# A change to a kernel

A Trainium2 kernel in raw Bass. Each change is traced through the code before it is run; then its result is given, and at the end why.

## The inputs

From the reference program:

~~~python
D_MODEL = 2048
BATCH = 1
SEQ = 256
DEPTH = 1
D_MIX = D_MODEL
D_POOL = D_MIX // 2
POOL_WINDOWS = (2, 4, 8, 16)
N_POOL_GROUPS = len(POOL_WINDOWS)
POOL_GROUP = D_POOL // N_POOL_GROUPS
D_ATTN = D_MIX - D_POOL
HEAD_DIM = 128
N_HEADS = D_ATTN // HEAD_DIM
IDX_HEADS = 16
IDX_DIM = 64
TOPK_MAX = 256
Q_BLOCK = 128
D_FF = 5632
CONV_WIDTH = 3
EPS = 1e-6
D_IN = D_POOL + 3 * D_ATTN + IDX_HEADS * IDX_DIM + IDX_DIM + IDX_HEADS
DEPTH_2 = 2
N_MIXERS = 2
N_FOX_LAYERS = (DEPTH_2 + 1) // 2
N_RET_LAYERS = DEPTH_2 // 2
FOX_HEAD_DIM = 128
FOX_HEADS = D_MODEL // FOX_HEAD_DIM
FOX_WIDTH = FOX_HEADS * FOX_HEAD_DIM
FOX_BLOCK = 128
FOX_IN_COLS = 4 * FOX_WIDTH + FOX_HEADS
RET_QK_DIM = 256
RET_HEADS = D_MODEL // RET_QK_DIM
RET_V_DIM = 2 * RET_QK_DIM
RET_QK_WIDTH = RET_HEADS * RET_QK_DIM
RET_V_WIDTH = RET_HEADS * RET_V_DIM
RET_CHUNK = 128
RET_IN_COLS = 2 * RET_QK_WIDTH + 2 * RET_V_WIDTH
ROPE_BASE = 10000.0
LN_EPS = 1e-5
GN_EPS = 1e-6
QK_EPS = 1e-6
def setup_inputs(seed=0):
    out = dict(first_inputs(seed))
    for name, value in second_inputs(seed + 1).items():
        if name != "x":
            out[name + "_2"] = value
    return out
def setup_inputs(seed=0):
    import zlib
    import numpy as np
    out = dict(_drawn_inputs(seed))
    spreads = {}
    factors = {'pool_scale': 4.675,
     'q_norm_g': 8.0,
     'k_norm_g': 8.0,
     'ffn_norm_g': 4.061,
     'conv_b': 8.0,
     'fox_b_f_2': 3.858,
     'fox_q_gain_2': 8.0,
     'fox_k_gain_2': 8.0}
    for name, (base, spread) in spreads.items():
        noise = np.random.default_rng([zlib.crc32(name.encode()), seed]).standard_normal(out[name].shape)
        drawn = base * np.exp(spread * noise) if base else spread * noise
        out[name] = jnp.asarray(drawn.astype(out[name].dtype))
    for name, factor in factors.items():
        out[name] = (out[name] * factor).astype(out[name].dtype)
    return out
~~~

## The kernel

This version passes the check below. Parts that the changes do not touch are left out, as marked.

~~~python
import numpy as np
import concourse.bass as bass
from concourse import mybir
from contextlib import ExitStack
F32 = mybir.dt.float32
F32R = mybir.dt.float32r
ALU = mybir.AluOpType
ACT = mybir.ActivationFunctionType
AX = mybir.AxisListType.X
P = 128
S = 256
TOK = S // P
D = 2048
KT = D // P
COL = 512
KC = 2
CH = KT // KC
NOUT = D // COL
HD = 128
# ... lines 20 to 30 left out
C_Q, C_K, C_V, C_QI, C_KI = 1024, 2048, 3072, 4096, 5120
NARROW = IDX_DIM + IDX_HEADS
NARROW_K = 8
D_FF = 5632
PAIRS = D_FF // COL
FOX_HEADS = 16
GROUP = 4
FOX_GROUPS = FOX_HEADS // GROUP
RET_HEADS, RET_QK, RET_V = 8, 256, 512
RET_PAIR = 2
RET_GROUPS = RET_HEADS // RET_PAIR
ALPHA = (2.0 * 2) ** 0.25
RAW = 4
SPLIT = 4
LEAD = SPLIT - 1
STRIDE, TAIL_STRIDE = 5, 3
# ... lines 47 to 52 stand in the diff
FOX_IN, FOX_OUT = 4 * CH, NOUT * 2
RET_IN, RET_OUT = 6 * CH, NOUT * 4
FFN_0 = L1_CHUNKS
FOX_0 = FFN_0 + PAIRS * (FFN_IN + FFN_OUT)
# ... lines 57 to 63 stand in the diff
        self.base, self.per, self.i = base, per, i
# ... lines 65 to 67 left out
    def plus(self, k):
        return Count(self.base + k, self.per, self.i)
# ... lines 70 to 73 left out
def constants():
    pen = np.zeros((P, 3 * P), np.float32)
# ... lines 76 to 87 left out
    rot = np.stack([np.cos(ang), np.sin(ang)]).astype(np.float32)
    rot = rot.reshape(2, TOK, P, P).transpose(2, 0, 1, 3)
# ... lines 90 to 93 left out
    return {
        "ident": np.eye(P, dtype=np.float32),
        "causal": pen,
        "poolband": np.ascontiguousarray(packed.reshape(P, -1), dtype=np.float32),
# ... lines 98 to 106 stand in the diff
        def sb(name, shape, dt=F32):
            return ctx.enter_context(nc.sbuf_tensor(name, shape, dt))
        def sem(name):
            return ctx.enter_context(nc.semaphore(name))
# ... lines 111 to 113 left out
        x_hi = sb("x_hi", [P, KT, S], F32R)
        x_lo = sb("x_lo", [P, KT, S], F32R)
        y_hi = sb("y_hi", [P, 8, S], F32R)
        y_lo = sb("y_lo", [P, 8, S], F32R)
        res = sb("res", [P, TOK, D])
        z = sb("z", [P, 6, TOK, COL])
        squares_out = z[:, 0:4, :, :].rearrange("p b t c -> p (b t c)").rearrange("p (t d) -> p t d", t=TOK)
        qk = sb("qk", [P, TOK, 8, HD])
# ... lines 122 to 130 left out
        pen = sb("pen", [P, 3 * P])
        top8 = sb("top8", [P, 2, 8])
        w_idx = sb("w_idx", [P, TOK, IDX_HEADS])
        ident = sb("ident_sb", [P, P])
        causal = sb("causal_sb", [P, 3 * P])
        ones = sb("ones", [P, P])
        rot = sb("rot", [P, 2, TOK, P])
        cols = sb("cols", [P, 4, P])
        gains = sb("gains", [P, 80])
# ... lines 140 to 142 left out
        rstd = sb("rstd", [P, 16])
# ... lines 144 to 154 left out
        mv = sb("mv", [P, TOK, 2])
        spare = z[:, 4:6, :, :].rearrange("p b t c -> p (b t c)")
        rows = spare[:, 0:4 * P].rearrange("p (r c) -> p r c", r=4)
# ... lines 158 to 171 left out
        up = part(0, 2, 2, S + 2)
        cg, cg2, cg3 = part(1032, 2, 2, S), part(2056, 2, 2, S), part(3080, 2, 2, S)
        th, act_t, act_r = part(4104, 2, S), part(4616, 2, S), part(5128, 2, S)
        gbc = part(0, 2, D)
        rp = arena[:, 4096:6144]
        acc = [[ctx.enter_context(nc.psum_tensor(f"acc{b}{t}", [P, COL], F32)) for t in range(TOK)]
# ... lines 178 to 188 stand in the diff
        xt_mm, xt_hi, xt_lo = sem("xt_mm"), sem("xt_hi"), sem("xt_lo")
        vec_mm, vec_sb = sem("vec_mm"), sem("vec_sb")
        dve = sem("dve_chain")
        dve_n = [0]
        idx_mm, idx_sb = sem("idx_mm"), sem("idx_sb")
# ... lines 194 to 201 stand in the diff
            "f_abs", "f_exp", "f_log", "f_lf", "f_mm", "f_sb"))
        want, got, added, pc = sem("power_want"), sem("power_got"), sem("power_added"), sem("power_const")
        W_RET = 4 + FOX_GROUPS + 1
        class Att:
            def __init__(self, p):
                self.normed = sem(p + "normed")
# ... lines 208 to 216 left out
        att, fox = Att("att_"), Att("fox_")
        r_rot, r_gated, r_tanh = sem("r_rot"), sem("r_gated"), sem("r_tanh")
        r_chain, r_rot_chain, fox_norm = sem("r_chain"), sem("r_rot_chain"), sem("fox_norm")
        dec_full, ln_full = sem("dec_full"), sem("ln_full")
        r_qk_mm, r_qk_sb, r_s_mm, r_st, r_o_mm = (sem("r_" + n) for n in ("qk_mm", "qk_sb", "s_mm", "st", "o_mm"))
        r_t, r_y, r_y_mm, r_hi, r_lo = (sem("r_" + n) for n in ("t", "y", "y_mm", "hi", "lo"))
        u_mm, u_aff, u_c1, u_conv, u_tanh, u_r, u_act, u_hi, u_lo = (sem("u_" + n) for n in (
            "mm", "aff", "c1", "conv", "tanh", "r", "act", "hi", "lo"))
        def tiles(w):
            return w.rearrange("(k p) c -> p k c", p=P)
        w_in_v, w_out_v, w_up_v, w_down_v = tiles(w_in), tiles(w_out), tiles(w_up), tiles(w_down)
        fox_in_v, fox_out_v = tiles(fox_w_in[0]), tiles(fox_w_out[0])
        ret_in_v, ret_out_v = tiles(ret_w_in[0]), tiles(ret_w_out[0])
        def block_out(eng, blk):
            eng.wait_ge(drained[blk.base % 2], blk.plus(2).over(2).at())
        def all_out(eng, blk):
            eng.wait_ge(drained[0], blk.plus(1).over(2).at())
            eng.wait_ge(drained[1], blk.over(2).at())
        block = ctx.enter_context(nc.Block())
        @block.sync
        def _(sp):
            def chunk(g, src, kk=KC, n=COL):
                if g.base >= RAW or g.i is not None:
                    sp.wait_ge(lo_done, g.at(1 - RAW))
# ... lines 241 to 248 stand in the diff
                for n in range(NOUT):
                    for c in range(kt // KC):
# ... lines 251 to 260 stand in the diff
            g = in_block(g, w_in_v, COL)
# ... lines 262 to 275 left out
            ffn_in(g, 0)
# ... lines 277 to 283 stand in the diff
                g = in_block(g, fox_in_v, b * D)
# ... lines 285 to 300 left out
            with sp.Fori(1, RET_GROUPS) as i:
# ... lines 302 to 311 stand in the diff
                pool.dma_start(dst, src).then_inc(s, 16)
# ... lines 313 to 332 left out
            load(pw, pool_w.rearrange("g (t p) d -> p (g t) d", p=P), c_full)
# ... lines 334 to 342 stand in the diff
            load(kiT[64:128, :], kiT[0:64, :], ki_full)
# ... lines 344 to 358 left out
            with pool.Fori(1, RET_GROUPS) as i:
                for h in range(RET_PAIR):
                    var_power(Count(W_RET - 2 + h, 2, i), GN_EPS)
# ... lines 362 to 367 stand in the diff
                return nc.tensor.matmul(o, l, r, start=start, stop=stop)
            def chunk(g, b, lhs_hi, lhs_lo, k0, first, last, kk=KC, n=COL):
# ... lines 370 to 382 left out
            def in_block(g, blk, step, slot, n=COL, kk=KC, build=None, hook=True):
                par = blk.base % 2
                if blk.plus(-1).some():
                    pe.wait_ge(drained[par], blk.over(2).at())
                for c in range(KT // kk):
                    if build is not None:
                        pe.wait_ge(xt_lo, 8 * build + c + 1)
                    chunk(g.plus(c), par, x_hi, x_lo, c * kk, c == 0, c == KT // kk - 1, kk, n)
                    if build is not None and c + 4 < 8:
                        xt(build, c + 4)
                    step(slot + c)
            def out_slot(g, blk, y0, kt, s, y=(y_hi, y_lo)):
                per = kt // KC
                nb, c = s // per, s % per
                par = (blk.base + nb) % 2
                if c == 0:
                    pe.wait_ge(drained[par], blk.plus(nb).over(2).at())
                chunk(g.plus(s), par, *y, y0 + c * KC, c == 0, c == per - 1)
            def out_blocks(g, blk, y0, kt, step, slot, y=(y_hi, y_lo)):
                for s in range(NOUT * kt // KC):
                    out_slot(g, blk, y0, kt, s, y)
                    step(slot + s)
# ... lines 405 to 410 stand in the diff
                        done = nc.tensor.transpose(M[j % 4][:, c:c + P],
                                                   res[:, t, (2 * j + k) * P:(2 * j + k + 1) * P], ident[:])
                done.then_inc(xt_mm, 1)
# ... lines 414 to 419 stand in the diff
                o = acc[par][0][:, 0:S]
                for c in range(KT // kk):
# ... lines 422 to 429 left out
                    done.then_inc(used, 1)
# ... lines 431 to 438 stand in the diff
# ... lines 439 to 456 left out
                elif what == "PT":
# ... lines 458 to 460 left out
                    for c in range(3):
# ... lines 462 to 467 stand in the diff
# ... lines 468 to 477 left out
            def att_slots(A, n, group, forget, blk0, stride=STRIDE):
                def step(s):
                    for h in range(GROUP):
# ... lines 481 to 487 stand in the diff
                    elif HALF_AT <= s < HALF_AT + 4:
                        if s == HALF_AT:
                            pe.wait_ge(lo[0], lo[1] - 2)
# ... lines 491 to 506 stand in the diff
# ... lines 507 to 566 left out
            for b in range(3):
# ... lines 568 to 586 stand in the diff
# ... lines 587 to 592 left out
                        for a in range(2):
                            for t in range(TOK):
                                c = a * S + t * P
# ... lines 596 to 609 stand in the diff
                in_block(g.plus(8), blk.plus(1), step, 8)
                pe.wait_ge(u_lo, pair.at(1, 4))
                out_blocks(g.plus(16), blk.plus(2), 0, 4,
                           ffn_slots(Count(PAIRS - 1), blk.plus(2)) if last else none, 0)
# ... lines 614 to 621 stand in the diff
                    pe.wait_ge(xt_lo, 24)
                    for t in range(TOK):
# ... lines 624 to 631 stand in the diff
                in_block(Count(FOX_0 + 1 + 8 * b), Count(FOX_B + 1 + b), forget, 8 * b)
            per = FOX_IN + FOX_OUT
            def fox_group(i):
# ... lines 635 to 642 left out
                pe.wait_ge(fox.y_lo, n.at(4))
                if not last:
# ... lines 645 to 651 stand in the diff
            def ret_step(what, n, h, group, blk0):
                if what == "T":
                    if h == 0:
                        all_out(pe, blk0)
                    pe.wait_ge(r_rot, group.at(1))
# ... lines 657 to 688 left out
            def ret_slots(n, group, blk0, stride=RET_STRIDE):
                def step(s):
                    for h in range(RET_PAIR):
# ... lines 692 to 698 stand in the diff
                in_block(Count(RET_0 + 8 * b), Count(RET_B + b), none, 8 * b)
            per = RET_IN + RET_OUT
            def ret_group(i):
# ... lines 702 to 709 left out
                pe.wait_ge(r_lo, n.at(2))
# ... lines 711 to 713 left out
                out_blocks(g.plus(48), blk.plus(6), 0, 8, step, 0)
# ... lines 715 to 722 stand in the diff
                return nc.scalar.activation(o, i_, f, **kw)
            def split(g, k):
                g = g.plus(k)
                if g.i is None and g.base >= TOTAL:
                    return
                act.wait_ge(raw_full[g.base % RAW], g.over(RAW).at(1, 16))
                if g.plus(1 - SPLIT).some():
                    act.wait_ge(used, g.at(1 - SPLIT))
                a_(w_hi[:, g.base % SPLIT, :], raw[:, g.base % RAW, :], ACT.Copy).then_inc(hi_done, 1)
# ... lines 732 to 755 left out
            def first_block(phase, g):
                for j in range(4):
                    xt_out(phase, j)
                for s in range(CH):
                    split(g, s + LEAD)
                    if s + 4 < 8:
# ... lines 762 to 767 stand in the diff
            def slots(g, n, step, s0=0):
                for s in range(s0, s0 + n):
                    split(g, s - s0 + LEAD)
                    step(s)
# ... lines 772 to 793 left out
            def att_slots(A, n, gq, gk, y0, half, stride=STRIDE):
                def step(s):
                    for h in range(GROUP):
                        m, r = n.plus(h), s - stride * h
                        if r in (0, 2, 3):
                            att_step(A, {0: "E", 2: "P", 3: "C"}[r], m, gq, gk)
                        elif r == 5:
                            act.wait_ge(A.y_mm, m.at(1))
                            a_(y_hi[:, y0 + h, :], M[3][:, 0:S], ACT.Copy, scale=half).then_inc(A.y_hi, 1)
                return step
            def att_tail(g, step):
                for s in range(TAIL):
                    if s < 8:
                        split(g, s + LEAD)
                    elif HALF_AT <= s < HALF_AT + 4:
                        split(g, s - HALF_AT + 8 + LEAD)
                    step(s)
# ... lines 811 to 828 stand in the diff
            def spread(s):
                if s == 11:
                    act.wait_ge(rbc_mm, 1)
                    a_(rbc, M[0][:, 0:S], ACT.Copy).then_inc(rbc_sb, 1)
# ... lines 833 to 866 left out
# ... lines 867 to 873 stand in the diff
            slots(Count(82), 8, step, 8)
            drain(Count(90), Count(17), 1, rms=True)
# ... lines 876 to 885 stand in the diff
# ... lines 886 to 928 left out
            with act.Fori(1, PAIRS - 1) as i:
# ... lines 930 to 937 stand in the diff
            def forget(s):
                if s == 9:
                    block_out(act, Count(FOX_B + 1))
                    a_(fT[:, 1, :], fT[:, 0, :], ACT.Abs).then_inc(f_abs, 1)
# ... lines 942 to 1021 left out
            with act.Fori(1, RET_GROUPS - 1) as i:
# ... lines 1023 to 1028 stand in the diff
            def link(ins):
                dve_n[0] += 1
                ins.then_inc(dve, 1)
                v.wait_ge(dve, dve_n[0])
            class Chain:
                def __init__(self, s, n, per):
                    self.s, self.n, self.per, self.k = s, n, per, 0
                def link(self, ins):
                    self.k += 1
                    ins.then_inc(self.s, 1)
                    v.wait_ge(self.s, self.n.at(0, self.per) + self.k)
            def split(g, k):
                g = g.plus(k)
                if g.i is None and g.base >= TOTAL:
                    return
                v.wait_ge(hi_done, g.at(1))
                a = g.base % SPLIT
                V.tensor_tensor(w_lo[:, a, :], raw[:, g.base % RAW, :], w_hi[:, a, :], ALU.subtract)\
                    .then_inc(lo_done, 1)
            def add_out(g, blk, nb):
                par = blk.base % 2
                v.wait_ge(used, g.at())
                v.wait_ge(drained[par], blk.over(2).at())
                v.wait_ge(drained[1 - par], blk.plus(1).over(2).at())
                for t in range(TOK):
                    c = slice(nb * COL, (nb + 1) * COL)
                    done = V.tensor_tensor(res[:, t, c], acc[par][t][:], res[:, t, c], ALU.add)
                done.then_inc(drained[par], 1)
            def out_slots(g, blk, kt, step=lambda s: None, s0=0, after=lambda nb: None):
                for nb in range(NOUT):
                    for c in range(kt // KC):
                        s = nb * (kt // KC) + c
                        split(g, s + LEAD)
                        step(s0 + s)
                    add_out(g.plus((nb + 1) * (kt // KC)), blk.plus(nb), nb)
                    after(nb)
# ... lines 1065 to 1074 left out
            def xt_out(phase, j):
# ... lines 1076 to 1083 left out
                if phase >= 2:
                    V.tensor_tensor(xl.rearrange("p k s -> p (k s)"), M[j % 4][:] if phase == 2 else tq[:, j % 2, :],
                                    xh.rearrange("p k s -> p (k s)"), ALU.subtract).then_inc(xt_lo, 1)
                    return
                c = (G_ATT, G_FFN)[phase] + 2 * j
                for k in range(2):
                    done = V.scalar_tensor_tensor(xl[:, k, :], M[j % 4][:, k * S:(k + 1) * S],
# ... lines 1091 to 1097 stand in the diff
                    if s + 4 < 8:
                        xt_out(phase, s + 4)
                if phase < 2:
                    v.wait_ge(ssq_done, phase + 1)
                    V.tensor_scalar(ssq[:, 0:TOK], ssq[:, 0:TOK], 1.0 / D, None, ALU.mult).then_inc(want, 1)
            def slots(g, n, step=lambda s: None, s0=0):
                for s in range(s0, s0 + n):
                    split(g, s - s0 + LEAD)
                    step(s)
# ... lines 1107 to 1141 left out
            def att_slots(A, n, y0, forget, head0, mask, stride=STRIDE):
                def one(h, r):
# ... lines 1144 to 1180 left out
                    elif r == 5:
                        v.wait_ge(A.y_hi, m.at(1))
                        V.scalar_tensor_tensor(y_lo[:, y0 + h, :], M[3][:, 0:S], 0.5 if forget else 1.0,
                                               y_hi[:, y0 + h, :], ALU.mult, ALU.subtract).then_inc(A.y_lo, 1)
                def step(s):
# ... lines 1186 to 1192 stand in the diff
                    elif HALF_AT <= s < HALF_AT + 4:
                        split(g, s - HALF_AT + 8 + LEAD)
                    step(s)
                    if s < 8 and s % 2 == 1:
                        add_out(g.plus(s + 1), blk.plus(s // 2), s // 2)
# ... lines 1198 to 1207 stand in the diff
            link(V.memset(small[:], 0.0))
            for k in range(LEAD):
                split(Count(0), k)
            v.wait_ge(vec_sb, 1)
# ... lines 1212 to 1260 left out
            def pool_step(s):
                topk(s)
                if 8 <= s < 16:
                    t = s - 8
                    v.wait_ge(py_hi, t + 1)
# ... lines 1266 to 1290 stand in the diff
                    return Count(pair.base * 4 + f, pair.per * 4, pair.i)
# ... lines 1292 to 1330 left out
            with v.Fori(1, PAIRS - 1) as i:
# ... lines 1332 to 1339 stand in the diff
            for t in range(TOK):
# ... lines 1341 to 1343 left out
            v.wait_ge(used, FOX_0 + 9)
# ... lines 1345 to 1378 left out
            def stats_after(first):
                def after(nb):
                    blk = Count(first + nb)
                    block_out(v, blk)
# ... lines 1383 to 1419 stand in the diff
                        v.wait_ge(r_rot, group.at(1))
# ... lines 1421 to 1491 left out
            last = RET_B + 10 * RET_GROUPS - 4
            out_slots(Count(TOTAL - RET_OUT), Count(last), 8, after=stats_after(last))
# ... lines 1494 to 1509 stand in the diff
    nc = bacc.Bacc("TRN2", target_bir_lowering=False, num_devices=1)
# ... lines 1511 to 1516 stand in the diff
# ... lines 1517 to 1520 left out
~~~

## The check

Each version is built for the chip and then run in the instruction-level simulator with its race detector on. The run must end, and the outputs must be finite and agree with the reference within bounds. A version can fail by a data race, a semaphore race, a deadlock, NaN or inf, wrong values, a read of memory that it has not written, or a refusal by the build. The simulator fills memory that was never written with NaN and refuses most reads of bytes that still belong to an earlier tile.

## Change 1, to the kernel above

~~~diff
--- before.py
+++ after.py
@@ -47,6 +47,7 @@
 TAIL = 3 * TAIL_STRIDE + 6
 HALF_AT = 9
 RET_STRIDE, RET_TAIL_STRIDE = 10, 8
+OUT_PARTS = ((1, 0), (1, D // 2), (0, 0), (0, D // 2))
 L1_CHUNKS = 16 + 2 + 16 + 24 + 16 + 24 + 8 + 8
 L1_BLOCKS = 2 + 1 + 2 + 3 + 8 + 3 + 4 + 8
 FFN_IN, FFN_OUT = 2 * CH, NOUT * 2
@@ -57,7 +58,7 @@
 RET_0 = FOX_0 + 1 + FOX_GROUPS * (FOX_IN + FOX_OUT)
 TOTAL = RET_0 + RET_GROUPS * (RET_IN + RET_OUT)
 FFN_B = L1_BLOCKS
-FOX_B = FFN_B + PAIRS * 6
+FOX_B = FFN_B + PAIRS * 6 + 4
 RET_B = FOX_B + 1 + FOX_GROUPS * 8 + 4
 class Count:
     def __init__(self, base, per=0, i=None):
@@ -98,9 +99,8 @@
         "rotary": np.ascontiguousarray(rot.reshape(P, -1), dtype=np.float32),
         "decay": np.ascontiguousarray(dec.reshape(P, -1), dtype=np.float32),
     }
-def mixers_kernel(nc, x, attn_norm_g, w_in, pool_w, pool_scale, q_norm_g, k_norm_g, w_out,
-                  ffn_norm_g, w_up, conv_w, conv_b, w_down, fox_w_in, fox_b_f, fox_q_gain,
-                  fox_k_gain, fox_w_out, ret_w_in, ret_w_out, ln_gain, ln_bias,
+def mixers_kernel(nc, x, w_in, pool_w, w_out, w_up, w_down, fox_w_in, fox_b_f, fox_w_out,
+                  ret_w_in, ret_w_out, ln_gain, ln_bias, vectors, taps,
                   ident_d, causal_d, poolband_d, rotary_d, decay_d, out):
     ctx = ExitStack()
     with ctx:
@@ -178,11 +178,12 @@
                for b in range(2)]
         M = [ctx.enter_context(nc.psum_tensor(f"mix{b}", [P, COL], F32)) for b in range(4)]
         G_ATT, G_FFN, G_POOL, G_Q, G_K, G_FQ, G_FK, G_LG, G_LB = 0, 16, 32, 40, 41, 42, 43, 44, 60
+        VECTORS = 76
         raw_full = [sem(f"raw_full{k}") for k in range(RAW)]
         hi_done, lo_done = sem("hi_done"), sem("lo_done")
         used = sem("used")
         drained = [sem("drained0"), sem("drained1")]
-        x_full, c_full = sem("x_full"), sem("c_full")
+        x_full, c_full = [sem("x_full0"), sem("x_full1")], sem("c_full")
         v_full, b_full = sem("v_full"), sem("b_full")
         xn_ready = sem("xn_ready")
         ssq_done = sem("ssq_done")
@@ -194,8 +195,8 @@
         rel_mm, rel_sb, rel_add = sem("rel_mm"), sem("rel_sb"), sem("rel_add")
         d_full, rbc_mm, rbc_sb, ki_part, ki_full, w_full = (sem(n) for n in (
             "diag_full", "rbc_mm", "rbc_sb", "ki_part", "ki_full", "w_full"))
-        xt_aff, ln_used = sem("xt_aff"), sem("ln_used")
-        c_ready, out_ready = sem("c_ready"), [sem(f"out_ready{t}") for t in range(TOK)]
+        xt_aff, ln_used, ln_centred, ln_scaled = (sem(n) for n in ("xt_aff", "ln_used", "ln_centred", "ln_scaled"))
+        c_ready, out_ready = sem("c_ready"), [sem(f"out_ready{k}") for k in range(len(OUT_PARTS))]
         pd_mm, pd_sb, py_mm, py_hi, py_lo = (sem(n) for n in ("pd_mm", "pd_sb", "py_mm", "py_hi", "py_lo"))
         out_sem = sem("out_sem")
         f_abs, f_exp, f_log, f_lf, f_mm, f_sb = (sem(n) for n in (
@@ -241,8 +242,8 @@
                 slot = g.base % RAW
                 sp.dma_start(raw[:, slot, 0:kk * n].rearrange("p (k c) -> p k c", k=kk), src)\
                     .then_inc(raw_full[slot], 16)
-            def in_block(g, w_v, c0, n=COL, kk=KC):
-                for c in range(KT // kk):
+            def in_block(g, w_v, c0, n=COL, kk=KC, first=0):
+                for c in range(first, KT // kk):
                     chunk(g.plus(c), w_v[:, c * kk:(c + 1) * kk, bass.ds(c0, n)], kk, n)
                 return g.plus(KT // kk)
             def out_blocks(g, w_v, k0, kt):
@@ -251,10 +252,12 @@
                         chunk(g.plus(n * (kt // KC) + c),
                               w_v[:, bass.ds(k0 + c * KC, KC), n * COL:(n + 1) * COL])
                 return g.plus(NOUT * kt // KC)
-            sp.dma_start(res[:, 0, :], x[0, 0:P, :]).then_inc(x_full, 16)
-            sp.dma_start(res[:, 1, :], x[0, P:S, :]).then_inc(x_full, 16)
+            x_v = x[0].rearrange("(t p) d -> p t d", p=P)
+            sp.dma_start(res[:, :, 0:D // 2], x_v[:, :, 0:D // 2]).then_inc(x_full[0], 16)
             g = Count(0)
-            g = in_block(g, w_in_v, C_QI)
+            chunk(g, w_in_v[:, 0:KC, C_QI:C_QI + COL])
+            sp.dma_start(res[:, :, D // 2:D], x_v[:, :, D // 2:D]).then_inc(x_full[1], 16)
+            g = in_block(g, w_in_v, C_QI, first=1)
             g = in_block(g, w_in_v, C_QI + COL)
             g = in_block(g, w_in_v, C_KI, NARROW, NARROW_K)
             g = in_block(g, w_in_v, 0)
@@ -277,7 +280,8 @@
             with sp.Fori(1, PAIRS) as i:
                 g = ffn_in(Count(FFN_0 + FFN_IN - per, per, i), i)
                 out_blocks(g, w_down_v, i * 4 - 4, 4)
-            out_blocks(Count(FOX_0 - FFN_OUT), w_down_v, 4 * PAIRS - 4, 4)
+            for half in range(2):
+                out_blocks(Count(FOX_0 - FFN_OUT + 4 * half), w_down_v, 4 * PAIRS - 4 + 2 * half, 2)
             g = in_block(Count(FOX_0), fox_in_v, 0)
             g = in_block(g, fox_in_v, 4 * D, FOX_HEADS, KT)
             for b in range(1, 4):
@@ -302,10 +306,12 @@
                 g = ret_in(Count(RET_0 + RET_IN - per, per, i), i)
                 out_blocks(g, ret_out_v, i * 8 - 8, 8)
             out_blocks(Count(TOTAL - RET_OUT), ret_out_v, 8 * RET_GROUPS - 8, 8)
-            for t in range(TOK):
-                sp.wait_ge(out_ready[t], 1)
-                sp.dma_start(out[0, t * P:(t + 1) * P, :], res[:, t, :]).then_inc(out_sem, 16)
-            sp.wait_ge(out_sem, 16 * TOK)
+            def store(k, t, c):
+                sp.wait_ge(out_ready[k], 1)
+                sp.dma_start(out[0, t * P:(t + 1) * P, c:c + D // 2], res[:, t, c:c + D // 2]).then_inc(out_sem, 16)
+            for k, (t, c) in enumerate(OUT_PARTS):
+                store(k, t, c)
+            sp.wait_ge(out_sem, 16 * len(OUT_PARTS))
         @block.gpsimd
         def _(pool):
             def load(dst, src, s):
@@ -334,9 +340,7 @@
             load(rot[:].rearrange("p a t c -> p (a t c)"), rotary_d, c_full)
             load(bfc[:], fox_b_f.rearrange("a h -> h a"), c_full)
             pool.wait_ge(vec_sb, 1)
-            for j in range(3):
-                load(rows[0:2 * D_FF // P, j, :], conv_w[j].rearrange("(j p) -> j p", p=P), b_full)
-            load(rows[0:2 * D_FF // P, 3, :], conv_b.rearrange("(j p) -> j p", p=P), b_full)
+            load(rows[0:2 * D_FF // P, :, :], taps.rearrange("a (j p) -> j a p", p=P), b_full)
             pool.wait_ge(drained[0], 2)
             load(wT[0:IDX_HEADS, :], kwT[64:64 + IDX_HEADS, :], w_full)
             pool.wait_ge(ki_part, 1)
@@ -362,6 +366,10 @@
             for h in range(RET_PAIR):
                 var_power(Count(W_RET + RET_HEADS - 2 + h), GN_EPS)
             var_power(Count(W_RET + RET_HEADS), LN_EPS)
+            for h in range(2):
+                pool.wait_ge(ln_scaled, h + 1)
+                c = slice(h * D // 2, (h + 1) * D // 2)
+                nc.gpsimd.tensor_tensor(res[:, 0, c], res[:, 0, c], gbc[:, 1, c], ALU.add).then_inc(out_ready[2 + h], 1)
         @block.tensor
         def _(pe):
             def mm(o, l, r, start, stop):
@@ -405,6 +413,12 @@
             def xt(phase, j):
                 if j >= 4:
                     pe.wait_ge(xt_lo, 8 * phase + j - 3)
+                if phase == 0:
+                    pe.wait_ge(x_full[j // 4], 16)
+                elif phase == 3:
+                    pe.wait_ge(xn_ready, 1 + j // 2)
+                else:
+                    block_out(pe, Count((FFN_B, FOX_B)[phase - 1] - 4 + j // 2))
                 for k in range(2):
                     for t in range(TOK):
                         c = k * S + t * P
@@ -414,6 +428,12 @@
             def xt_start(phase):
                 for j in range(4):
                     xt(phase, j)
+            def last_out(g, blk, y0, phase):
+                for s in range(NOUT):
+                    out_slot(g, blk, y0, 2, s)
+                    if phase < 3 and s >= 2:
+                        xt(phase, 2 * s - 4)
+                        xt(phase, 2 * s - 3)
             def narrow_block(g, blk, n, kk):
                 par = blk.base % 2
                 all_out(pe, blk)
@@ -431,8 +451,6 @@
             none = lambda s: None
             def att_step(A, what, n, h, group, forget, blk0):
                 if what == "T":
-                    if h == 0:
-                        all_out(pe, blk0)
                     pe.wait_ge(A.normed, group.at(1))
                     if n.some():
                         pe.wait_ge(A.qk_sb, n.at())
@@ -462,6 +480,8 @@
                         done = nc.tensor.transpose(M[2][:, c * P:(c + 1) * P], p_sb[:, c * P:(c + 1) * P], ident[:])
                     done.then_inc(A.p_mm, 1)
                 elif what == "V":
+                    if h == 0:
+                        all_out(pe, blk0)
                     pe.wait_ge(A.p_sb, n.at(1))
                     if n.some():
                         pe.wait_ge(A.y_lo, n.at())
@@ -481,7 +501,7 @@
                         if s - stride * h in ATT_AT:
                             att_step(A, ATT_AT[s - stride * h], n.plus(h), h, group, forget, blk0)
                 return step
-            def att_tail(g, blk, y0, step, y0_last, lo):
+            def att_tail(g, blk, y0, step, y0_last, lo, phase):
                 for s in range(TAIL):
                     if s < 8:
                         out_slot(g, blk, y0, 4, s)
@@ -491,16 +511,15 @@
                         out_slot(g.plus(8), blk.plus(4), y0_last, 2, s - HALF_AT)
                     step(s)
                 pe.wait_ge(*lo)
-                out_blocks(g.plus(12), blk.plus(8), y0_last + 2, 2, none, 0)
-            pe.wait_ge(v_full, 16 * 10)
-            nc.tensor.transpose(M[0][:, 0:76], rows[0:76, 3, :], ident[0:76, 0:76]).then_inc(vec_mm, 1)
+                last_out(g.plus(12), blk.plus(8), y0_last + 2, phase)
+            pe.wait_ge(v_full, 16 * 2)
+            nc.tensor.transpose(M[0][:, 0:76], rows[0:VECTORS, 3, :], ident[0:VECTORS, 0:VECTORS]).then_inc(vec_mm, 1)
             pe.wait_ge(vec_sb, 1)
             def spread(s):
                 if s == 10:
                     pe.wait_ge(d_full, 1)
                     pe.wait_ge(xt_lo, 8)
                     mm(M[0][:, 0:S], ones[:], diag, True, True).then_inc(rbc_mm, 1)
-            pe.wait_ge(x_full, 32)
             xt_start(0)
             in_block(Count(0), Count(0), none, 0, build=0)
             in_block(Count(8), Count(1), spread, 8)
@@ -568,19 +587,19 @@
                 in_block(Count(34 + 8 * b), Count(5 + b), pool_step, 8 * b)
             pe.wait_ge(py_lo, 8)
             out_blocks(Count(58), Count(8), 0, 4, none, 0)
+            pe.wait_ge(b_full, 16)
+            n = 2 * D_FF // P
+            for j in range(4):
+                done = nc.tensor.transpose(M[0][:, j * P:j * P + n], rows[0:n, j, :], ident[0:n, 0:n])
+            done.then_inc(vec_mm, 1)
             out_blocks(Count(66), Count(12), 4, 4, none, 0)
+            pe.wait_ge(vec_sb, 2)
             step = att_slots(att, Count(0), Count(0), False, Count(8))
             for b in range(3):
                 in_block(Count(74 + 8 * b), Count(16 + b), step, 8 * b)
             pe.wait_ge(att.y_lo, 4)
             step = att_slots(att, Count(4), Count(1), False, Count(19), TAIL_STRIDE)
-            att_tail(Count(98), Count(19), 0, step, 4, (att.y_lo, 8))
-            pe.wait_ge(b_full, 16 * 4)
-            n = 2 * D_FF // P
-            for j in range(4):
-                done = nc.tensor.transpose(M[0][:, j * P:j * P + n], rows[0:n, j, :], ident[0:n, 0:n])
-            done.then_inc(vec_mm, 1)
-            pe.wait_ge(vec_sb, 2)
+            att_tail(Count(98), Count(19), 0, step, 4, (att.y_lo, 8), 1)
             def ffn_slots(pair, blk0):
                 def step(s):
                     if s % 2 == 0 and s < 8:
@@ -596,14 +615,12 @@
                                 done = nc.tensor.transpose(M[f][:, c:c + P], z[:, a, t, f * P:(f + 1) * P], ident[:])
                         done.then_inc(u_mm, 1)
                 return step
-            all_out(pe, Count(FFN_B))
-            xt_start(1)
             in_block(Count(FFN_0), Count(FFN_B), none, 0, build=1)
             in_block(Count(FFN_0 + 8), Count(FFN_B + 1), none, 8)
             per = FFN_IN + FFN_OUT
             def ffn_pair(i, last):
                 g = Count(FFN_0 + FFN_IN - per, per, i) if not last else Count(FOX_0 - 2 * FFN_OUT - FFN_IN)
-                blk = Count(FFN_B + 2 - 6, 6, i) if not last else Count(FOX_B - 10)
+                blk = Count(FFN_B + 2 - 6, 6, i) if not last else Count(FOX_B - 14)
                 pair = Count(-1, 1, i) if not last else Count(PAIRS - 2)
                 step = ffn_slots(pair, blk)
                 in_block(g, blk, step, 0)
@@ -614,8 +631,10 @@
             with pe.Fori(1, PAIRS - 1) as i:
                 ffn_pair(i, False)
             ffn_pair(None, True)
+            pe.wait_ge(u_lo, 4 * PAIRS - 2)
+            out_blocks(Count(FOX_0 - FFN_OUT), Count(FOX_B - 8), 4, 2, none, 0)
             pe.wait_ge(u_lo, 4 * PAIRS)
-            out_blocks(Count(FOX_0 - FFN_OUT), Count(FOX_B - 4), 4, 4, none, 0)
+            last_out(Count(FOX_0 - 4), Count(FOX_B - 4), 6, 2)
             def forget(s):
                 if s == 11:
                     pe.wait_ge(c_ready, 1)
@@ -624,8 +643,6 @@
                         done = nc.tensor.transpose(M[0][:, t * 16:(t + 1) * 16], cT[:, t * P:(t + 1) * P],
                                                    ident[0:FOX_HEADS, 0:FOX_HEADS])
                     done.then_inc(f_mm, 1)
-            all_out(pe, Count(FOX_B))
-            xt_start(2)
             in_block(Count(FOX_0), Count(FOX_B), none, 0, build=2)
             narrow_block(Count(FOX_0 + 8), Count(FOX_B + 1), FOX_HEADS, KT)
             for b in range(1, 4):
@@ -645,7 +662,7 @@
                     out_blocks(g.plus(32), blk.plus(4), 0, 4, none, 0)
                     return
                 step = att_slots(fox, Count(FOX_HEADS - 4), Count(FOX_GROUPS - 1), True, blk.plus(4), TAIL_STRIDE)
-                att_tail(g.plus(32), blk.plus(4), 0, step, 4, (fox.y_lo, FOX_HEADS))
+                att_tail(g.plus(32), blk.plus(4), 0, step, 4, (fox.y_lo, FOX_HEADS), 3)
             with pe.Fori(1, FOX_GROUPS - 1) as i:
                 fox_group(i)
             fox_group(None)
@@ -692,7 +709,6 @@
                         if s - stride * h in RET_AT:
                             ret_step(RET_AT[s - stride * h], n.plus(h), h, group, blk0)
                 return step
-            pe.wait_ge(xn_ready, 1)
             xt_start(3)
             in_block(Count(RET_0), Count(RET_B), none, 0, build=3)
             for b in range(1, 6):
@@ -715,8 +731,12 @@
             with pe.Fori(1, RET_GROUPS - 1) as i:
                 ret_group(i)
             ret_group(None)
-            pe.wait_ge(r_lo, RET_HEADS)
-            out_blocks(Count(TOTAL - RET_OUT), Count(RET_B + 10 * RET_GROUPS - 4), 0, 8, none, 0, (x_hi, x_lo))
+            def last_head(s):
+                if s == 1:
+                    pe.wait_ge(r_lo, RET_HEADS)
+            pe.wait_ge(r_lo, RET_HEADS - 1)
+            out_blocks(Count(TOTAL - RET_OUT), Count(RET_B + 10 * RET_GROUPS - 4), 0, 8, last_head, 0,
+                       (x_hi, x_lo))
         @block.scalar
         def _(act):
             def a_(o, i_, f, **kw):
@@ -762,6 +782,8 @@
                         xt_out(phase, s + 4)
                     elif phase < 2 and s < 6:
                         t = s - 4
+                        if t == 0:
+                            act.wait_ge(x_full[1], 16) if phase == 0 else all_out(act, Count(FFN_B))
                         done = a_(squares_out[:, t, :], res[:, t, :], ACT.Square, accum_out=ssq[:, t:t + 1])
                         if t == TOK - 1:
                             done.then_inc(ssq_done, 1)
@@ -811,18 +833,10 @@
                 slots(g.plus(12), 4, none)
             def load(dst, src):
                 act.dma_start(dst, src).then_inc(v_full, 16)
-            load(rows[0:16, 3, :], attn_norm_g.rearrange("(j p) -> j p", p=P))
-            load(rows[16:32, 3, :], ffn_norm_g.rearrange("(j p) -> j p", p=P))
-            load(rows[32:40, 3, :], pool_scale.rearrange("(j p) -> j p", p=P))
-            load(rows[40:41, 3, :], q_norm_g.rearrange("(j p) -> j p", p=P))
-            load(rows[41:42, 3, :], k_norm_g.rearrange("(j p) -> j p", p=P))
-            load(rows[42:43, 3, :], fox_q_gain)
-            load(rows[43:44, 3, :], fox_k_gain)
-            load(rows[44:60, 3, :], ln_gain[0].rearrange("(j p) -> j p", p=P))
-            load(rows[60:76, 3, :], ln_bias[0].rearrange("(j p) -> j p", p=P))
             load(ident[:], ident_d)
+            load(rows[0:VECTORS, 3, :], vectors)
             act.wait_ge(vec_mm, 1)
-            a_(gains[:, 0:76], M[0][:, 0:76], ACT.Copy).then_inc(vec_sb, 1)
+            a_(gains[:, 0:VECTORS], M[0][:, 0:VECTORS], ACT.Copy).then_inc(vec_sb, 1)
             act.wait_ge(vec_sb, 1)
             for k in range(LEAD):
                 split(Count(0), k)
@@ -867,7 +881,11 @@
             drain(Count(50), Count(6), 1, rms=True)
             slots(Count(50), 8, pool_step, 16)
             drain(Count(58), Count(7), 2, [(pd_mm, 8)], rms=True)
-            slots(Count(58), 16, none)
+            slots(Count(58), 8, none)
+            act.wait_ge(vec_mm, 2)
+            a_(cols[:].rearrange("p a c -> p (a c)"), M[0][:], ACT.Copy).then_inc(vec_sb, 1)
+            act.wait_ge(vec_sb, 2)
+            slots(Count(66), 8, none)
             step = att_slots(att, Count(0), G_Q, G_K, 0, 1.0)
             slots(Count(74), 8, step)
             drain(Count(82), Count(16), 0, [(att.normed, 1)], rms=True)
@@ -876,10 +894,6 @@
             slots(Count(90), 8, step, 16)
             drain(Count(98), Count(18), 2, [(att.o_mm, 4)], rms=True)
             att_tail(Count(98), att_slots(att, Count(4), G_Q, G_K, 4, 1.0, TAIL_STRIDE))
-            act.wait_ge(vec_mm, 2)
-            a_(cols[:].rearrange("p a c -> p (a c)"), M[0][:], ACT.Copy).then_inc(vec_sb, 1)
-            act.wait_ge(vec_sb, 2)
-            all_out(act, Count(FFN_B))
             def ffn_slots(pair, y0=0):
                 def tile(f):
                     return Count(pair.base * 4 + f, pair.per * 4, pair.i)
@@ -930,8 +944,7 @@
                 ffn_pair(i)
             step = ffn_slots(Count(PAIRS - 1), 4)
             ffn_pair(PAIRS - 1, step)
-            step(8)
-            slots(Count(FOX_0 - FFN_OUT), 8, none)
+            slots(Count(FOX_0 - FFN_OUT), 8, step, 8)
             g = Count(FOX_0)
             first_block(2, g)
             drain(g.plus(8), Count(FOX_B), 0)
@@ -1023,6 +1036,11 @@
                 ret_group(i, none)
             ret_group(RET_GROUPS - 1, ret_slots(Count(RET_HEADS - 2), x_hi, RET_TAIL_STRIDE))
             slots(Count(TOTAL - RET_OUT), 16, none)
+            act.wait_ge(got, W_RET + RET_HEADS + 1)
+            act.wait_ge(ln_centred, 1)
+            for h in range(2):
+                c = slice(h * D // 2, (h + 1) * D // 2)
+                a_(res[:, 0, c], res[:, 0, c], ACT.Copy, scale=rstd[:, 0:1]).then_inc(ln_scaled, 1)
         @block.vector
         def _(v):
             V = nc.vector
@@ -1091,7 +1109,7 @@
                                                   gains[:, c + k:c + k + 1], xh[:, k, :], ALU.mult, ALU.subtract)
                 done.then_inc(xt_lo, 1)
             def first_block(phase, g):
-                for j in range(4):
+                for j in (range(4), range(2, 4), range(2, 4), ())[phase]:
                     xt_out(phase, j)
                 for s in range(CH):
                     split(g, s + LEAD)
@@ -1186,7 +1204,16 @@
                     for h in range(GROUP):
                         one(h, s - stride * h)
                 return step
-            def att_tail(g, blk, step, after=lambda nb: None):
+            def last_out(g, blk, phase, after=lambda nb: None):
+                for nb in range(NOUT):
+                    if phase < 3 or nb == 0:
+                        split(g, nb + LEAD)
+                    if phase < 3 and nb == NOUT - 1:
+                        xt_out(phase, 0)
+                        xt_out(phase, 1)
+                    add_out(g.plus(1 + nb), blk.plus(nb), nb)
+                    after(nb)
+            def att_tail(g, blk, step, phase, after=lambda nb: None):
                 for s in range(TAIL):
                     if s < 8:
                         split(g, s + LEAD)
@@ -1198,10 +1225,7 @@
                     elif HALF_AT <= s < HALF_AT + 4:
                         nb = s - HALF_AT
                         add_out(g.plus(9 + nb), blk.plus(4 + nb), nb)
-                for nb in range(NOUT):
-                    split(g, 12 + nb + LEAD)
-                    add_out(g.plus(13 + nb), blk.plus(8 + nb), nb)
-                    after(nb)
+                last_out(g.plus(12), blk.plus(8), phase, after)
             V.memset(minus[:], -1.0)
             V.memset(isc, 0.0)
             V.memset(ones[:], 1.0)
@@ -1266,25 +1290,24 @@
                     V.scalar_tensor_tensor(y_lo[:, t, :], M[t % 2][:, 0:S], gains[:, G_POOL + t:G_POOL + t + 1],
                                            y_hi[:, t, :], ALU.mult, ALU.subtract).then_inc(py_lo, 1)
             slots(Count(34), 24, pool_step)
-            def norm_step(A, link, zr, s0, k):
+            def norm_step(A, link, zr, s0, k, every=1):
                 def step(s):
-                    if s0 <= s < s0 + 4:
-                        norm_qk(A, link, s - s0, zr, k)
+                    if s in range(s0, s0 + 4 * every, every):
+                        norm_qk(A, link, (s - s0) // every, zr, k)
                 return step
             def both(one, two):
                 def step(s):
                     one(s)
                     two(s)
                 return step
-            out_slots(Count(58), Count(8), 4, norm_step(att, link, Count(6), 0, Count(1)))
+            out_slots(Count(58), Count(8), 4, norm_step(att, link, Count(6), 0, Count(1), 2))
             out_slots(Count(66), Count(12), 4)
             slots(Count(74), 24, both(att_slots(att, Count(0), 0, False, 0, pen),
                                       norm_step(att, link, Count(17), 18, Count(2))))
-            att_tail(Count(98), Count(19), att_slots(att, Count(4), 4, False, 0, pen, TAIL_STRIDE))
-            v.wait_ge(used, FFN_0)
-            link(V.memset(up[:, :, :, 0:2], 0.0))
+            att_tail(Count(98), Count(19), att_slots(att, Count(4), 4, False, 0, pen, TAIL_STRIDE), 1)
             g = Count(FFN_0)
             first_block(1, g)
+            link(V.memset(up[:, :, :, 0:2], 0.0))
             slots(g.plus(8), 8)
             def ffn_slots(pair, y0=0):
                 def tile(f):
@@ -1332,8 +1355,8 @@
                 ffn_pair(i)
             step = ffn_slots(Count(PAIRS - 1), 4)
             ffn_pair(PAIRS - 1, step)
-            step(8)
-            out_slots(Count(FOX_0 - FFN_OUT), Count(FOX_B - 4), 4)
+            out_slots(Count(FOX_0 - FFN_OUT), Count(FOX_B - 8), 2, step, 8)
+            last_out(Count(FOX_0 - 4), Count(FOX_B - 4), 2)
             g = Count(FOX_0)
             first_block(2, g)
             v.wait_ge(xt_mm, 24)
@@ -1383,37 +1406,48 @@
                     sums_in[nb] = row_stats(nb)
                 return after
             att_tail(Count(RET_0 - 2 * FOX_OUT), Count(RET_B - 12),
-                     att_slots(fox, Count(12), 4, True, 12, causal, TAIL_STRIDE), stats_after(RET_B - 4))
+                     att_slots(fox, Count(12), 4, True, 12, causal, TAIL_STRIDE), 3, stats_after(RET_B - 4))
             row_norms(W_RET - 1, sums_in[-1])
+            g = Count(RET_0)
+            split(g, 0)
             v.wait_ge(got, W_RET)
-            for t in range(TOK):
-                done = V.tensor_scalar(res[:, t, :], res[:, t, :], mv[:, t, 0:1], rstd[:, t:t + 1],
-                                       ALU.subtract, ALU.mult)
-            done.then_inc(xn_ready, 1)
-            v.wait_ge(xn_ready, 1)
+            def normalise(nb):
+                c = slice(nb * COL, (nb + 1) * COL)
+                for t in range(TOK):
+                    done = V.tensor_scalar(res[:, t, c], res[:, t, c], mv[:, t, 0:1], rstd[:, t:t + 1],
+                                           ALU.subtract, ALU.mult)
+                done.then_inc(xn_ready, 1)
+            normalise(0)
+            normalise(1)
+            xt_out(3, 0)
+            xt_out(3, 1)
+            split(g, 1)
+            normalise(2)
+            xt_out(3, 2)
+            split(g, 2)
+            normalise(3)
+            xt_out(3, 3)
+            v.wait_ge(xn_ready, NOUT)
             def rotate(group, zr):
-                ch = Chain(r_rot_chain, group, 3)
+                ch = Chain(r_rot_chain, group, 7)
                 def step(s):
-                    if not 24 <= s < 26:
+                    if s not in (18, 20, 22, 24):
                         return
-                    t = s - 24
-                    if t == 0:
+                    a, t = (s - 18) // 4, (s - 18) // 2 % 2
+                    if s == 18:
                         block_out(v, zr)
                     m = rp.rearrange("p (x a h c) -> p x a h c", x=4, a=2, h=2)
-                    for a in range(2):
-                        src = z[:, a, t, :].rearrange("p (h f c) -> p h f c", h=2, f=2)
-                        cos = rot[:, 0, t:t + 1, :].to_broadcast([P, 2, P])
-                        sin = rot[:, 1, t:t + 1, :].to_broadcast([P, 2, P])
-                        V.tensor_tensor(m[:, 0, a], src[:, :, 0, :], cos, ALU.mult)
-                        V.tensor_tensor(m[:, 1, a], src[:, :, 1, :], sin, ALU.mult)
-                        V.tensor_tensor(m[:, 2, a], src[:, :, 0, :], sin, ALU.mult)
-                        done = V.tensor_tensor(m[:, 3, a], src[:, :, 1, :], cos, ALU.mult)
-                    ch.link(done)
-                    for a in range(2):
-                        dst = qk[:, t, 4 * a:4 * a + 4, :].rearrange("p (h f) c -> p h f c", h=2)
-                        V.tensor_tensor(dst[:, :, 0, :], m[:, 0, a], m[:, 1, a], ALU.subtract)
-                        done = V.tensor_tensor(dst[:, :, 1, :], m[:, 2, a], m[:, 3, a], ALU.add)
-                    if t == 0:
+                    src = z[:, a, t, :].rearrange("p (h f c) -> p h f c", h=2, f=2)
+                    cos = rot[:, 0, t:t + 1, :].to_broadcast([P, 2, P])
+                    sin = rot[:, 1, t:t + 1, :].to_broadcast([P, 2, P])
+                    V.tensor_tensor(m[:, 0, a], src[:, :, 0, :], cos, ALU.mult)
+                    V.tensor_tensor(m[:, 1, a], src[:, :, 1, :], sin, ALU.mult)
+                    V.tensor_tensor(m[:, 2, a], src[:, :, 0, :], sin, ALU.mult)
+                    ch.link(V.tensor_tensor(m[:, 3, a], src[:, :, 1, :], cos, ALU.mult))
+                    dst = qk[:, t, 4 * a:4 * a + 4, :].rearrange("p (h f) c -> p h f c", h=2)
+                    V.tensor_tensor(dst[:, :, 0, :], m[:, 0, a], m[:, 1, a], ALU.subtract)
+                    done = V.tensor_tensor(dst[:, :, 1, :], m[:, 2, a], m[:, 3, a], ALU.add)
+                    if s < 24:
                         ch.link(done)
                     else:
                         done.then_inc(r_rot, 1)
@@ -1494,16 +1528,16 @@
             row_norms(W_RET + RET_HEADS, sums_in[-1])
             v.wait_ge(ln_full, 64)
             for t in range(TOK):
-                done = V.scalar_tensor_tensor(res[:, t, :], res[:, t, :], mv[:, t, 0:1], gbc[:, 0, :],
-                                              ALU.subtract, ALU.mult)
-            link(done)
+                V.scalar_tensor_tensor(res[:, t, :], res[:, t, :], mv[:, t, 0:1], gbc[:, 0, :],
+                                       ALU.subtract, ALU.mult).then_inc(ln_centred, 1)
+            v.wait_ge(ln_centred, 2)
             v.wait_ge(got, W_RET + RET_HEADS + 1)
-            for t in range(TOK):
-                V.scalar_tensor_tensor(res[:, t, :], res[:, t, :], rstd[:, t:t + 1], gbc[:, 1, :],
-                                       ALU.mult, ALU.add).then_inc(out_ready[t], 1)
-NAMES = ["x", "attn_norm_g", "w_in", "pool_w", "pool_scale", "q_norm_g", "k_norm_g", "w_out",
-         "ffn_norm_g", "w_up", "conv_w", "conv_b", "w_down", "fox_w_in_2", "fox_b_f_2", "fox_q_gain_2",
-         "fox_k_gain_2", "fox_w_out_2", "ret_w_in_2", "ret_w_out_2", "ln_gain_2", "ln_bias_2"]
+            for k, (t, c) in enumerate(OUT_PARTS[:2]):
+                c = slice(c, c + D // 2)
+                V.scalar_tensor_tensor(res[:, t, c], res[:, t, c], rstd[:, t:t + 1], gbc[:, 1, c],
+                                       ALU.mult, ALU.add).then_inc(out_ready[k], 1)
+NAMES = ["x", "w_in", "pool_w", "w_out", "w_up", "w_down", "fox_w_in_2", "fox_b_f_2", "fox_w_out_2",
+         "ret_w_in_2", "ret_w_out_2", "ln_gain_2", "ln_bias_2"]
 def kernel(**inputs):
     import concourse.bacc as bacc
     from concourse.bass_utils import run_bass_kernel_spmd
@@ -1511,6 +1545,10 @@
     arrays, args = {}, []
     for name in NAMES:
         arrays[f"in_{name}"] = np.ascontiguousarray(inputs[name])
+    arrays["in_vectors"] = np.concatenate([np.asarray(v).reshape(-1, P) for v in (
+        inputs["attn_norm_g"], inputs["ffn_norm_g"], inputs["pool_scale"], inputs["q_norm_g"], inputs["k_norm_g"],
+        inputs["fox_q_gain_2"], inputs["fox_k_gain_2"], inputs["ln_gain_2"][0], inputs["ln_bias_2"][0])])
+    arrays["in_taps"] = np.concatenate([np.asarray(inputs["conv_w"]), np.asarray(inputs["conv_b"])[None]])
     arrays.update({f"const_{k}": a for k, a in constants().items()})
     for name, a in arrays.items():
         args.append(nc.dram_tensor(name, a.shape, mybir.dt.from_np(a.dtype), kind="ExternalInput").ap())
~~~

### Trace

**1. Hunks in order.**
- `OUT_PARTS` is new. `FOX_B` grows by 4.
- The kernel arguments pack nine vectors into `vectors` [76,128] and the conv taps into `taps` [4, 2·D_FF].
- `x_full` becomes two semaphores. New: `ln_centred`, `ln_scaled`, and four `out_ready`.
- SP: `x` is loaded by column halves around chunk 0, the last `w_down` chunks come as two k-halves, and there are four stores.
- Pool: one taps load, and a final add on `res[:, 0]`.
- PE: waits inside `xt`, `last_out`, `all_out` moved from "T" to "V", taps transposed earlier, `last_head`.
- Act: squares wait, earlier `cols` copy, final scale.
- DVE: `last_out`, `norm_step` spacing, moved `up` memset, split normalise, four-step `rotate`, final halves.

**2. Packed inputs.** Rows: 16+16+8+1+1+1+1+16+16 = 76 = `VECTORS`, in the order of G_ATT 0, G_FFN 16, G_POOL 32, 40, 41, 42, 43, 44, 60. `NAMES` followed by vectors, taps and constants matches the signature. The Act queue makes two loads, so `v_full` reaches 32 = 16*2. Taps: 88 rows × 4 × 128 into `rows[0:88]`, one DMA, `b_full` 16. It is issued after `vec_sb` ≥ 1, so the vectors in `rows[..., 3, :]` have already been transposed and copied.

**3. Input halves.** `xt(0, j)` reads columns 256j..256j+255. j 0..3 ends at 1023 and waits `x_full[0]`; j 4..7 waits `x_full[1]`. Do the squares read an unordered half? Act waits `x_full[1]` at s = 4, and the first half reaches Act through `xt_mm`. SP sends chunk 0, then `first=1` sends 1..7; the count still returns g+8.

**4. Taps moved.** Transposes write M[0] columns 128j..128j+87, and the copy reads all 512. Are columns 88..127 unwritten? `xt(0, 0)` wrote k·256 + t·128 + 128, the full 512, earlier. Earlier readers of M[0] in the pool steps finish before `py_lo` 8, which PE waits for. Act has split up to chunk 68 when it waits `vec_mm` 2. That split needs `used` ≥ 65, and PE reaches 66 before the transposes. PE waits `vec_sb` 2 before attention touches M[0]. No cycle.

**5. `last_out`, phase 1.** L1_BLOCKS = 31, and Count(19)+8 = 27 = FFN_B-4. `block_out` for 27 wants drained[1] ≥ 29//2 = 14, which is the odd blocks 1..27. Correct. xt j = 0,1 needs block 27 (columns 0..511); j = 2,3 needs 28; j = 4..7 needs 29 and 30.

DVE at nb = 3 runs `xt_out(1,0)` before `add_out` 3: can it hang? PE at s = 2 issues chunk g+2, then xt 0 and 1, whose block 27 was added at nb = 0. Act has done `split` g+6, which needs `used` ≥ g+3, met after s = 2. It then runs its own `xt_out`. So DVE proceeds. PE's xt 2,3 need block 28, already added at nb = 1. `first_block` takes up at `range(2, 4)`. Splits by DVE: g+3..g+6, then FFN_0+3 onward, without a gap.

Are the M banks free? `pe.wait_ge(*lo)` with y_lo 8 precedes them. `x_hi` is rewritten only after `xt_mm`; the Trainium skill states that matmuls start and complete in program order, so the projection reads are over.

**6. Last FFN output.** FOX_B-14 = FFN_B+56, as `FFN_B - 4 + 6i` gives at i = 10. Following blocks: +58..61, FOX_B-8 = +62, FOX_B-4 = +66. SP k offsets are 40 and 42, four chunks each; PE y0 is 4, then 6. `u_lo` 42 covers tiles 4,5 and 44 covers 6,7. Act and DVE each do 8 splits. `step(8)` now follows one split of g+3, which needs `used` ≥ g, already met by the pair's last chunk. The bodies of steps 9 and up are left out. xt(2) follows u_lo 44, so the M readers are finished.

**7. `all_out` in "V".** "T" reads `qk`, guarded by `A.normed`. For h = 0 with n > 0, M is guarded by `qk_sb`, as for h > 0. For n = 0 in fox, the first T follows a chunk of block FOX_B+5, whose `in_block` waits for FOX_B+3 drained. "V" reads the value block and keeps the full wait.

**8. `norm_step`, `up`.** `range(0, 8, 2)` gives indexes 0..3, inside the eight slots. The `up` memset follows `add_out`'s `used` ≥ FFN_0 and precedes `ffn_slots`.

**9. Phase 3.** DVE's `last_out` splits only RET_0-1; then `split(g, 0)`, 1, 2 fill the rest and `first_block` continues at RET_0+3. Act has already split to RET_0+2, needing `used` ≥ RET_0-1, reachable by PE. `xn_ready` reaches 2 before `xt_out(3, 0)`, and PE's j = 0..3 need 1,1,2,2. j = 4,5 needs 3, j = 6,7 needs 4, and the later normalises wait on neither. No circle. Normalised columns match those transposed. Act's `tq` waits are left out, but the j order is unchanged.

**10. `rotate`.** Slots 18, 20, 22, 24 give (a,t) = (0,0),(0,1),(1,0),(1,1). Links: 2+2+2+1 = 7, equal to the new `per`. Each overwrite of `m` follows a linked read. Does writing `qk` at 18 instead of 24 race with the previous group's T? With stride 10, head 1 starts at 10, and `block_out(v, zr)` requires, if `zr` is the key block, PE past chunk 15. The value of `zr`, `RET_AT`, and any other user of `rp` are left out; `z[:, a]` with a = 0,1 points to the first two blocks, drained by slot 18.

**11. `last_head`.** `step(s)` runs after slot s. Slots 0,1 read tiles 0..3, head 6's 512 columns, with r_lo 7; slots 2,3 read tiles 4..7 after r_lo 8.

**12. Ending.** DVE centres t = 0, `ln_centred` 1; Act waits that and `got`, then scales the halves by `rstd[:, 0:1]`. Pool waits `ln_scaled` h+1, adds `gbc[:, 1]`, and raises out_ready[2], [3], which are (0,0) and (0,1024). `gbc` reaches Pool ordered through DVE's `ln_full` 64, Act, then Pool. DVE does row 1 for indexes 0,1. All of Pool's operands are in SBUF, which it may access; the Trainium skill bars only PSUM. A per-partition scale is an ordinary ACTIVATE operand there. Stores give 64 on `out_sem`.

**13. Weighing.** No printed line yields a fault. The riskiest new access is the early `rotate` write to `qk` and `rp`, closed for `qk` by `block_out(v, zr)` and for its own links by `per` 7. Next is the DVE `xt_out` ahead of the last `add_out`, closed by PE issuing xt 0,1 at s = 2. The forecast is a pass, with residual risk in the left-out ret steps.

Verdict before the run: it passes the check (chance of passing: 80 in 100).

### Result

The version passed the check.

## Why change 1 passed

A near version failed with a semaphore race:

~~~text
SemaphoreRace: PE (I-1726) waits for semaphore $109 x_full >= 16, which can be met by SP (I-52) (incremented it to 16) and also by SP (I-54) (incremented it to 32): on hardware the wait may pass after either.
~~~

From that version to this one:

~~~diff
--- before.py
+++ after.py
@@ -184,5 +184,5 @@
         used = sem("used")
         drained = [sem("drained0"), sem("drained1")]
-        x_full, c_full = sem("x_full"), sem("c_full")
+        x_full, c_full = [sem("x_full0"), sem("x_full1")], sem("c_full")
         v_full, b_full = sem("v_full"), sem("b_full")
         xn_ready = sem("xn_ready")
@@ -254,8 +254,8 @@
                 return g.plus(NOUT * kt // KC)
             x_v = x[0].rearrange("(t p) d -> p t d", p=P)
-            sp.dma_start(res[:, :, 0:D // 2], x_v[:, :, 0:D // 2]).then_inc(x_full, 16)
+            sp.dma_start(res[:, :, 0:D // 2], x_v[:, :, 0:D // 2]).then_inc(x_full[0], 16)
             g = Count(0)
             chunk(g, w_in_v[:, 0:KC, C_QI:C_QI + COL])
-            sp.dma_start(res[:, :, D // 2:D], x_v[:, :, D // 2:D]).then_inc(x_full, 16)
+            sp.dma_start(res[:, :, D // 2:D], x_v[:, :, D // 2:D]).then_inc(x_full[1], 16)
             g = in_block(g, w_in_v, C_QI, first=1)
             g = in_block(g, w_in_v, C_QI + COL)
@@ -415,5 +415,5 @@
                     pe.wait_ge(xt_lo, 8 * phase + j - 3)
                 if phase == 0:
-                    pe.wait_ge(x_full, 16 * (1 + j // 4))
+                    pe.wait_ge(x_full[j // 4], 16)
                 elif phase == 3:
                     pe.wait_ge(xn_ready, 1 + j // 2)
@@ -784,5 +784,5 @@
                         t = s - 4
                         if t == 0:
-                            act.wait_ge(x_full, 32) if phase == 0 else all_out(act, Count(FFN_B))
+                            act.wait_ge(x_full[1], 16) if phase == 0 else all_out(act, Count(FFN_B))
                         done = a_(squares_out[:, t, :], res[:, t, :], ACT.Square, accum_out=ssq[:, t:t + 1])
                         if t == TOK - 1:
~~~

The place most easily broken is the split load of `x`. SP starts `res[:, :, 0:D // 2]`, then weight chunk 0, then `res[:, :, D // 2:D]`. Chunk 0 has no `lo_done` wait because its base is below `RAW`, so both halves can be in flight together.

PE needs only the first half for j = 0..3, whose columns end at 1023, and the second for j = 4..7.

The near version counted both halves on one `x_full` and waited `16 * (1 + j // 4)`. Its message says PE's wait for 16 can be met by SP I-52 (incremented it to 16) or by I-54 (to 32). I-52 and I-54 are the two half loads, the only instructions that raise `x_full`. The rule is in the message. The Trainium skill's page on DMA bandwidth and descriptors gives the hardware ground: a DMA raises its semaphore by parts from up to 16 engines, so two in flight on one semaphore can reach 16 before the first has landed. PE could then transpose stale columns (not run on a chip).

Here `x_full[0]` and `x_full[1]` each receive one DMA's 16, and `pe.wait_ge(x_full[j // 4], 16)` names the half it reads. Act's `act.wait_ge(x_full[1], 16)` precedes the squares. The kernel before the change shared one semaphore too, but PE waited for the full total, `pe.wait_ge(x_full, 32)`.

The trace in hindsight. The forecast was right. Step 3 decided the near version's point: it matched each j to its half and its semaphore. It never said why one shared semaphore would fail, and step 13 ranked other places as riskiest.

The 7 links of `rotate`, `FOX_B-14` = `FFN_B+56`, drained 14 for block 27 and 64 on `out_sem` all recount. Step 7's "block FOX_B+5" and step 10's `zr`, `RET_AT` and head start rest on left-out lines, as do the later FFN steps in step 6. The clean run settles those doubts for the simulator's checks, though not by showing which line orders them.

To carry over. When one load is split into several DMAs so that a reader can start on the first part, check that each part in flight has its own semaphore and that each reader waits on the one for the part it reads, itself or through an engine that has waited on it, as the first half reaches Act through `xt_mm`. A partial count on a semaphore shared by parts in flight together does not say which part landed; only the full total does.
